# Deferring the attention-times-values step by one unit and re-banking the turned probabilities in the mixer's head-pair pipeline

A Trainium2 kernel in raw Bass, reviewed for correctness before it was run.

## The reference

~~~python
import jax
import jax.numpy as jnp
from jax import lax
import numpy as np
D_MODEL = 1024
BATCH = 1
SEQ = 256
DEPTH = 2
HEAD_DIM = 64
DIL_PATTERNS = ((128, 1), (512, 4), (2048, 16))
DIL_HEADS_PER_GROUP = 4
DIL_HEADS = len(DIL_PATTERNS) * DIL_HEADS_PER_GROUP
DIL_QBLOCK = 64
NA_HEADS = 8
GRID_W = 64
NA_ROWS_MAX = 8
NA_COLS = 16
NA_QCOLS = 16
D_FF = 2816
ROPE_THETA = 10000.0
RMS_EPS = 1e-6
NEG_INF = -1e30
DIL_QKV = 3 * DIL_HEADS * HEAD_DIM
NA_QKV = 3 * NA_HEADS * HEAD_DIM
IN_WIDTH = DIL_QKV + NA_QKV + 2 * D_MODEL
kernel_name = 'hybrid_dilated_neighbourhood_macaron'
def rms_norm(x, g):
    x32 = x.astype(jnp.float32)
    y = x32 * lax.rsqrt(jnp.mean(x32 * x32, axis=-1, keepdims=True) + RMS_EPS)
    return (y * g.astype(jnp.float32)).astype(x.dtype)
def swiglu(x, w_up, w_down):
    gate, up = jnp.split(x @ w_up, 2, axis=-1)
    return (jax.nn.silu(gate) * up) @ w_down
def rotary(t, pos):
    half = HEAD_DIM // 2
    inv_freq = ROPE_THETA ** (-jnp.arange(half, dtype=jnp.float32) / half)
    ang = pos.astype(jnp.float32)[:, None] * inv_freq[None, :]
    cos = jnp.cos(ang).astype(t.dtype)
    sin = jnp.sin(ang).astype(t.dtype)
    t1, t2 = t[..., :half], t[..., half:]
    return jnp.concatenate([t1 * cos - t2 * sin, t2 * cos + t1 * sin], axis=-1)
def dilated_window_attention(q, k, v, dilation, half):
    b, g, s, hd = q.shape
    sub_len = s // dilation
    bq = min(DIL_QBLOCK, sub_len)
    nb = -(-sub_len // bq)
    padded = nb * bq
    nk = bq + 2 * half
    def to_sub(t):
        return t.reshape(b, g, sub_len, dilation, hd).transpose(0, 1, 3, 2, 4)
    qs = jnp.pad(to_sub(q), ((0, 0), (0, 0), (0, 0), (0, padded - sub_len), (0, 0)))
    qs = qs.reshape(b, g, dilation, nb, bq, hd)
    key_idx = np.arange(nb)[:, None] * bq + np.arange(nk)[None, :]
    kpad = ((0, 0), (0, 0), (0, 0), (half, padded - sub_len + half), (0, 0))
    ks = jnp.pad(to_sub(k), kpad)[:, :, :, key_idx]
    vs = jnp.pad(to_sub(v), kpad)[:, :, :, key_idx]
    q_pos = np.arange(nb)[:, None] * bq + np.arange(bq)[None, :]
    k_pos = key_idx - half
    rel = k_pos[:, None, :] - q_pos[:, :, None]
    valid = (np.abs(rel) <= half) & (k_pos[:, None, :] >= 0) & (k_pos[:, None, :] < sub_len)
    scores = jnp.einsum('bgrnqd,bgrnkd->bgrnqk', qs, ks).astype(jnp.float32) * (hd ** -0.5)
    scores = jnp.where(valid, scores, NEG_INF)
    m = jnp.max(scores, axis=-1, keepdims=True)
    p = jnp.exp(scores - m)
    den = jnp.sum(p, axis=-1)
    o = jnp.einsum('bgrnqk,bgrnkd->bgrnqd', p.astype(v.dtype), vs).astype(jnp.float32) / den[..., None]
    lse = m[..., 0] + jnp.log(den)
    o = o.reshape(b, g, dilation, padded, hd)[:, :, :, :sub_len]
    o = o.transpose(0, 1, 3, 2, 4).reshape(b, g, s, hd)
    lse = lse.reshape(b, g, dilation, padded)[..., :sub_len].transpose(0, 1, 3, 2).reshape(b, g, s)
    return o, lse
def neighbourhood_attention(q, k, v, rel_bias):
    b, nh, s, hd = q.shape
    rows = s // GRID_W
    kr = min(NA_ROWS_MAX, rows)
    n_cb = GRID_W // NA_QCOLS
    kcw = 2 * NA_QCOLS
    q_cols = np.arange(GRID_W).reshape(n_cb, NA_QCOLS)
    key_cols = (np.clip(np.arange(n_cb) * NA_QCOLS - NA_QCOLS // 2, 0, GRID_W - kcw)[:, None]
                + np.arange(kcw)[None, :])
    win_lo = np.clip(q_cols - NA_COLS // 2, 0, GRID_W - NA_COLS)
    col_valid = ((key_cols[:, None, :] >= win_lo[:, :, None])
                 & (key_cols[:, None, :] < win_lo[:, :, None] + NA_COLS))
    col_idx = np.clip(key_cols[:, None, :] - q_cols[:, :, None] + NA_COLS - 1, 0, 2 * NA_COLS - 2)
    row_ids = np.arange(rows)
    row_lo = np.clip(row_ids - kr // 2, 0, rows - kr)
    row_idx = row_lo[:, None] + np.arange(kr)[None, :] - row_ids[:, None] + NA_ROWS_MAX - 1
    bias = rel_bias.astype(jnp.float32)[:, row_idx][..., col_idx]
    bias = jnp.where(col_valid[:, :, None, :], bias.transpose(1, 0, 3, 4, 2, 5), NEG_INF)
    kg = k.reshape(b, nh, rows, GRID_W, hd)
    vg = v.reshape(b, nh, rows, GRID_W, hd)
    q_rows = q.reshape(b, nh, rows, n_cb, NA_QCOLS, hd).transpose(2, 0, 1, 3, 4, 5)
    scale = hd ** -0.5
    def one_row(args):
        q_r, lo, bias_r = args
        k_r = lax.dynamic_slice_in_dim(kg, lo, kr, axis=2)[:, :, :, key_cols]
        v_r = lax.dynamic_slice_in_dim(vg, lo, kr, axis=2)[:, :, :, key_cols]
        sc = jnp.einsum('bhcqd,bhrckd->bhcqrk', q_r, k_r).astype(jnp.float32) * scale + bias_r
        p = jax.nn.softmax(sc.reshape(b, nh, n_cb, NA_QCOLS, kr * kcw), axis=-1).reshape(sc.shape)
        return jnp.einsum('bhcqrk,bhrckd->bhcqd', p.astype(v.dtype), v_r)
    out = lax.map(one_row, (q_rows, jnp.asarray(row_lo, dtype=jnp.int32), bias))
    return out.reshape(rows, b, nh, GRID_W, hd).transpose(1, 2, 0, 3, 4).reshape(b, nh, s, hd)
def hybrid_mixer(h, w_in, rel_bias, w_branch_a, w_branch_b, w_out, pos):
    b, s, _ = h.shape
    proj = h @ w_in
    a_qkv = proj[..., :DIL_QKV]
    b_qkv = proj[..., DIL_QKV:DIL_QKV + NA_QKV]
    gate_a, gate_b = jnp.split(jax.nn.sigmoid(proj[..., DIL_QKV + NA_QKV:]), 2, axis=-1)
    def heads(t, n):
        return t.reshape(b, s, n, HEAD_DIM).transpose(0, 2, 1, 3)
    qa, ka, va = (heads(t, DIL_HEADS) for t in jnp.split(a_qkv, 3, axis=-1))
    qa, ka = rotary(qa, pos), rotary(ka, pos)
    outs, lses = [], []
    for gi, (window, dilation) in enumerate(DIL_PATTERNS):
        grp = slice(gi * DIL_HEADS_PER_GROUP, (gi + 1) * DIL_HEADS_PER_GROUP)
        o, lse = dilated_window_attention(qa[:, grp], ka[:, grp], va[:, grp], dilation, (window // 2) // dilation)
        outs.append(o)
        lses.append(lse)
    mix_w = jax.nn.softmax(jnp.stack(lses), axis=0)
    ya = jnp.sum(mix_w[..., None] * jnp.stack(outs), axis=0).astype(h.dtype)
    ya = ya.transpose(0, 2, 1, 3).reshape(b, s, DIL_HEADS_PER_GROUP * HEAD_DIM)
    qb, kb, vb = (heads(t, NA_HEADS) for t in jnp.split(b_qkv, 3, axis=-1))
    yb = neighbourhood_attention(qb, kb, vb, rel_bias)
    yb = yb.transpose(0, 2, 1, 3).reshape(b, s, NA_HEADS * HEAD_DIM)
    merged = gate_a * (ya @ w_branch_a) + gate_b * (yb @ w_branch_b)
    return merged @ w_out
def setup_inputs(seed: int = 0) -> dict:
    key = jax.random.key(seed)
    ks = jax.random.split(key, 14)
    f32 = jnp.float32
    def normal(k, shape, scale):
        return jax.random.normal(k, shape, f32) * scale
    def gain(k, shape):
        return 1.0 + 0.05 * jax.random.normal(k, shape, f32)
    return {
        'x': normal(ks[0], (BATCH, SEQ, D_MODEL), 1.0),
        'ffn1_norm': gain(ks[1], (DEPTH, D_MODEL)),
        'ffn1_w_up': normal(ks[2], (DEPTH, D_MODEL, 2 * D_FF), D_MODEL ** -0.5),
        'ffn1_w_down': normal(ks[3], (DEPTH, D_FF, D_MODEL), D_FF ** -0.5),
        'mix_norm': gain(ks[4], (DEPTH, D_MODEL)),
        'w_in': normal(ks[5], (DEPTH, D_MODEL, IN_WIDTH), D_MODEL ** -0.5),
        'na_rel_bias': normal(ks[6], (DEPTH, NA_HEADS, 2 * NA_ROWS_MAX - 1, 2 * NA_COLS - 1), 0.1),
        'w_branch_a': normal(ks[7], (DEPTH, DIL_HEADS_PER_GROUP * HEAD_DIM, D_MODEL), (DIL_HEADS_PER_GROUP * HEAD_DIM) ** -0.5),
        'w_branch_b': normal(ks[8], (DEPTH, NA_HEADS * HEAD_DIM, D_MODEL), (NA_HEADS * HEAD_DIM) ** -0.5),
        'w_out': normal(ks[9], (DEPTH, D_MODEL, D_MODEL), D_MODEL ** -0.5),
        'ffn2_norm': gain(ks[10], (DEPTH, D_MODEL)),
        'ffn2_w_up': normal(ks[11], (DEPTH, D_MODEL, 2 * D_FF), D_MODEL ** -0.5),
        'ffn2_w_down': normal(ks[12], (DEPTH, D_FF, D_MODEL), D_FF ** -0.5),
        'final_norm': gain(ks[13], (D_MODEL,)),
    }
def reference(x, ffn1_norm, ffn1_w_up, ffn1_w_down, mix_norm, w_in, na_rel_bias, w_branch_a,
              w_branch_b, w_out, ffn2_norm, ffn2_w_up, ffn2_w_down, final_norm):
    pos = jnp.arange(x.shape[1])
    for l in range(DEPTH):
        x = x + 0.5 * swiglu(rms_norm(x, ffn1_norm[l]), ffn1_w_up[l], ffn1_w_down[l])
        x = x + hybrid_mixer(rms_norm(x, mix_norm[l]), w_in[l], na_rel_bias[l], w_branch_a[l],
                             w_branch_b[l], w_out[l], pos)
        x = x + 0.5 * swiglu(rms_norm(x, ffn2_norm[l]), ffn2_w_up[l], ffn2_w_down[l])
    return rms_norm(x, final_norm)
_drawn_inputs = setup_inputs
def setup_inputs(seed=0):
    import zlib
    import numpy as np
    out = dict(_drawn_inputs(seed))
    spreads = {}
    factors = {'mix_norm': 3.63, 'na_rel_bias': 3.984}
    for name, (base, spread) in spreads.items():
        noise = np.random.default_rng([zlib.crc32(name.encode()), seed]).standard_normal(out[name].shape)
        drawn = base * np.exp(spread * noise) if base else spread * noise
        out[name] = jnp.asarray(drawn.astype(out[name].dtype))
    for name, factor in factors.items():
        out[name] = (out[name] * factor).astype(out[name].dtype)
    return out
~~~

## The kernel before

This version passed the check below.

Parts that the change does not touch are left out, as marked.

~~~python
from contextlib import ExitStack
import concourse.bass as bass
import numpy as np
from concourse import mybir
ALU = mybir.AluOpType
ACT = mybir.ActivationFunctionType
F32 = mybir.dt.float32
F32R = mybir.dt.float32r
BF16 = mybir.dt.bfloat16
P = 128
SEQ = 256
TT = SEQ // P
D = 1024
KT = D // P
DEPTH = 2
D_FF = 2816
HD = 64
HALF = HD // 2
DIL_PATTERNS = ((128, 1), (512, 4), (2048, 16))
GROUPS = len(DIL_PATTERNS)
GROUP_HEADS = 4
DIL_HEADS = GROUPS * GROUP_HEADS
NA_HEADS = 8
HEADS = DIL_HEADS + NA_HEADS
GRID_W = 64
NA_COLS = 16
REL_ROWS, REL_COLS = 15, 31
DIL_W = DIL_HEADS * HD
STRIDE = DIL_PATTERNS[1][1]
RUN = SEQ // STRIDE
assert all(d % STRIDE == 0 for _, d in DIL_PATTERNS[1:]) and P % RUN == 0
NA_W = NA_HEADS * HD
NA_AT = 3 * DIL_W
GATE_AT = NA_AT + 3 * NA_W
EPS = 1e-6
NEG_INF = -1e30
NB = 512
GAP = 1920
UNIT = 2048
RING = 3
FC = 256
CHUNKS = D_FF // FC
F_UNITS = 3 * CHUNKS
M_UNITS = 30
L_UNITS = 2 * F_UNITS + M_UNITS
F1_AT, M_AT, F2_AT = 0, F_UNITS, F_UNITS + M_UNITS
assert F_UNITS % RING == 0 and M_UNITS % RING == 0
PHASES = 3
PAIRS = HEADS // 2
DIL_PAIRS = DIL_HEADS // 2
NA_BLOCKS = GRID_W // NA_COLS
NA_KCOLS = 2 * NA_COLS
ROWS_N = SEQ // GRID_W
NA_KEYS = ROWS_N * NA_KCOLS
NA_Q = SEQ // NA_BLOCKS
REL_SPAN = 2 * ROWS_N - 1
STRIP = (REL_SPAN - 1) * REL_COLS + NA_KCOLS + NA_COLS
NA_KINDS = 3
KIND = (0, 1, 1, 2)
assert NA_COLS * NA_HEADS == P and NA_KEYS == P and 2 * NA_Q == P and NA_BLOCKS == 2 * TT
V_AT, VC_AT, NQ_AT, G_AT, BA_AT, BB_AT, O_AT = 6, 8, 9, 15, 23, 24, 26
PROJ_CHUNKS = 12
QK_CHUNKS = (0, 1, 2, 5, 6)
Y_AT = 22
C_MASK = 0
C_BLOCK = C_MASK + TT * SEQ
C_NAMASK = C_BLOCK + (GROUPS - 1) * P
C_COS = C_NAMASK + GRID_W
C_SIN = C_COS + TT * HALF
C_IDENT = C_SIN + TT * HALF
C_ALL = C_IDENT + P
def chunk_steps(i):
    if i < 4:
        return (2 * i, 2 * i + 1)
    if i == 4:
        return (VC_AT,)
    return (NQ_AT + 2 * (i - 5), NQ_AT + 2 * (i - 5) + 1)
def step_chunk(m):
    for i in range(PROJ_CHUNKS):
        if m in chunk_steps(i):
            return i, chunk_steps(i).index(m)
    return None, 0
def pair_step(p):
    return NQ_AT + p if p < DIL_PAIRS else G_AT + 1 + p - DIL_PAIRS
def step_pair(m):
    for p in range(PAIRS):
        if pair_step(p) == m:
            return p
    return None
def build(nc, x_in, gains, w_up, w_down, w_in, rel_bias, w_a, w_b, w_out, consts, out):
    bias_rows = nc.dram_tensor("bias_rows", [DEPTH, P, NA_HEADS, TT, NA_KEYS], F32, kind="Internal").ap()
    bias_strips = nc.dram_tensor("bias_strips", [DEPTH, P, STRIP], F32, kind="Internal").ap()
    bias_kinds = nc.dram_tensor("bias_kinds", [P, NA_KINDS, DEPTH, REL_SPAN * NA_KCOLS], F32, kind="Internal").ap()
    v_rows = nc.dram_tensor("v_rows", [DEPTH, SEQ, NA_W], F32, kind="Internal").ap()
    with ExitStack() as ctx:
        def sb(name, shape, dt=F32):
            return ctx.enter_context(nc.sbuf_tensor(name, shape, dt))
        def sem(name):
            return ctx.enter_context(nc.semaphore(name))
# ... lines 100 to 105 left out
        a_both = sb("a_both", [P, KT, 2, SEQ], F32R)
        qT = sb("qT", [P, PAIRS, SEQ])
        kT = sb("kT", [P, PAIRS, SEQ])
        v = sb("v", [P, TT, DIL_W])
        v_near = sb("v_near", [P, NA_BLOCKS, NA_W])
# ... lines 111 to 115 left out
        probs = sb("probs", [P, 2, TT, SEQ])
        probsT = sb("probsT", [P, 2, TT, SEQ])
        o_dil = sb("o_dil", [P, DIL_HEADS, TT, HD])
        y = sb("y", [P, TT, GROUP_HEADS * HD + NA_W])
        yT_hi = sb("yT_hi", [P, 6, SEQ], F32R)
        yT_lo = sb("yT_lo", [P, 6, SEQ], F32R)
        top = sb("top", [P, HEADS, TT])
        neg_top = sb("neg_top", [P, HEADS, TT])
        den = sb("den", [P, HEADS, TT])
        rden = sb("rden", [P, 2, TT])
        mix = sb("mix", [P, 5, GROUP_HEADS * TT])
# ... lines 127 to 145 left out
        u_low, u_sum, tanh_u, v_low = (blocks(flat_gates, 4 + i) for i in range(4))
        flat_probsT = probsT[:, :, :, :].rearrange("p a t k -> p (a t k)")
        hT, half_rstd_rows = blocks(flat_probsT, 0), flat_probsT[:, NB:NB + SEQ]
        last_hT_hi, last_hT_lo = yT_hi[:, 0:2, :], yT_lo[:, 0:2, :]
# ... lines 150 to 157 left out
        sin = cst[:, C_SIN:C_IDENT].rearrange("p (t d) -> p t d", t=TT)
        ident = cst[:, C_IDENT:C_ALL]
        mean_sq4, rstd, half_rstd, half_rstd2, minus_half, eps4 = (stat[:, i, :] for i in range(6))
        half_sums = stat[:, 6:8, :]
        banks = [ctx.enter_context(nc.psum_tensor(f"banks{i}", [P, 2, NB], F32)) for i in range(4)]
        bank = [banks[i // 2][:, i % 2, :] for i in range(8)]
        U_BANKS, V_BANKS = banks[0], banks[1]
        TR = (2, 3, 4, 6)
        ROWS = 7
        ACC = ((4, 5), (6, 7))
        PROJ = ((0, 1), (4, 5))
        SC = (6, 7)
        PT, OB = (2, 3), 3
        YT = (6, 7, 2)
        BANK_A = ((0, 1), (6, 7))
        BANK_B = ((4, 2), (5, 3))
        MT = (0, 1)
        x_loaded = [sem(f"x_loaded{g}") for g in range(4)]
        ident_loaded = sem("ident_loaded")
        warm_set = sem("warm_set")
        consts_loaded = sem("consts_loaded")
        gain_loaded = sem("gain_loaded")
        gain_rows_loaded = sem("gain_rows_loaded")
        gain_turned = sem("gain_turned")
        gainT_ready = sem("gainT_ready")
# ... lines 183 to 231 left out
        exp_done = sem("exp_done")
        probsT_done = sem("probsT_done")
        probsT_read = sem("probsT_read")
        pv_done = sem("pv_done")
        rden_done = sem("rden_done")
        o_read = sem("o_read")
        mix_chain = sem("mix_chain")
        mix_exp_in = sem("mix_exp_in")
# ... lines 240 to 258 left out
        GROUP_END = ((0, 0), (0, 1), (1, 0), (1, 1))
        LAST = DEPTH * PHASES
        def groups(ph):
            return GROUP_END if ph == LAST else GROUP4
        def residues(rows):
            return rows.rearrange("(j r) d -> r j d", r=STRIDE)
        def stream_part(tile, r):
            at = r * RUN % P
            return tile[at:at + RUN, r * RUN // P, :]
        def yT_parts(yT, j):
            src = bank[YT[j]][:, :].rearrange("p (f s) -> p f s", f=2)
            if j == 0:
                return [(yT[:, 0:2, :], src)]
            return [(by_residue(yT[:, 2 * j + f, :]), by_block(src[:, f, :])) for f in range(2)]
        def keys(h):
            return SEQ if h < GROUP_HEADS else P
        def first_key_col(c):
            return min(max(c * NA_COLS - NA_COLS // 2, 0), GRID_W - NA_KCOLS)
        def by_block(flat):
            return flat.rearrange("p (c g s) -> p g c s", c=NA_BLOCKS, s=NA_COLS // STRIDE)
        def by_residue(flat):
            return flat.rearrange("p (g c s) -> p g c s", c=NA_BLOCKS, s=NA_COLS // STRIDE)
        def unit_used(eng, l, at, u, c=None):
            n = l * L_UNITS + at + u + 1 + RING
            eng.wait_ge(split_free, n if c is None else n + c * 3)
        def load_x(eng, g):
            t, n = GROUP4[g]
            runs = x[:, t, n * NB:(n + 1) * NB]
            for i in range(P // RUN):
# ... lines 288 to 406 left out
        def _(pool):
# ... lines 408 to 442 left out
            for i in range(NA_KINDS):
                part = kinds[:, i, :, :, :].rearrange("p l d k -> p (l d) k")
                more = na_mask[:, i, :].unsqueeze(1).to_broadcast([P, DEPTH * REL_SPAN, NA_KCOLS])
                pool.tensor_tensor(part, part, more, ALU.add).then_inc(kinds_masked, 1)
            pool.wait_ge(kinds_masked, NA_KINDS)
            pool.dma_start(bias_kinds.rearrange("p i l y -> p (i l y)"),
# ... lines 449 to 463 left out
            for l in range(DEPTH):
# ... lines 465 to 472 left out
                pool.wait_ge(mix_ready, l + 1)
                pool.wait_ge(o_read, l * PAIRS + DIL_PAIRS)
                oh = o_dil[:, :, :, :].rearrange("p h t d -> p (h t) d")
                wts = mix_d[:, :, :].rearrange("p g j -> p (g j)").unsqueeze(2).to_broadcast([P, DIL_HEADS * TT, HD])
# ... lines 477 to 490 left out
        def _(act):
            act.dma_start(ident, consts[:, C_IDENT:C_ALL]).then_inc(ident_loaded, 16)
            act.dma_start(gain_rows[0:DEPTH * PHASES * KT, :],
                          gains[0:LAST, :].rearrange("g (k p) -> (g k) p", p=P)).then_inc(gain_rows_loaded, 16)
            load_x(act, 1)
            def hi(l, at, u, c=None):
                slot = (at + u) % RING
                n = l * L_UNITS + at + u
# ... lines 499 to 588 left out
            def mixer(l):
                ph = l * PHASES + 1
                input_begin(l, ph, M_AT)
                for m in range(M_UNITS):
# ... lines 593 to 596 left out
                    i, _ = step_chunk(m - 1)
                    if i is not None and chunk_steps(i)[-1] == m - 1:
                        if 1 <= i < GROUPS or i == 5:
                            act.wait_ge(rope_done, (l * GROUPS + min(i, GROUPS)) * 2)
                        if i in (6, 7):
                            act.wait_ge(qkT_done, l * 5 + i - 2)
                        for t in range(TT):
# ... lines 604 to 620 left out
                            act.activation(dst, src[:, 0:w], ACT.Copy, scale=rstd[:, t:t + 1]).then_inc(proj_read, 1)
                    p = step_pair(m)
                    if p is not None:
                        for hh in range(2):
                            h = 2 * p + hh
                            act.wait_ge(neg_top_done, l * HEADS + h + 1)
                            for t in range(TT):
                                part = probs[:, hh, t, 0:keys(h)]
                                e = act.activation(part, part, ACT.Exp,
                                                   bias=neg_top[:, h, t:t + 1], accum_out=den[:, h, t:t + 1])
                            e.then_inc(exp_done, 1)
                    for j, i in enumerate(QK_CHUNKS):
                        if m == chunk_steps(i)[-1] + 2:
                            act.wait_ge(qkT_done, l * 5 + j + 1)
                            for s in range(2):
                                ft = bank[PROJ[i % 2][s]][:, :].rearrange("p (f s) -> p f s", f=2)
                                if i < GROUPS:
                                    dst = (qT, kT)[s][:, 2 * i:2 * i + 2, :]
                                else:
                                    at = DIL_PAIRS + 2 * s
                                    dst = (qT, kT)[i - 5][:, at:at + 2, :]
                                is_q = (i < GROUPS and s == 0) or i == 5
                                if i == 5:
                                    for f in range(2):
                                        turned = act.activation(by_block(dst[:, f, :]), by_residue(ft[:, f, :]), ACT.Copy,
                                                                scale=HD ** -0.5)
                                    turned.then_inc(qkT_read, 1)
                                    continue
                                act.activation(dst, ft, ACT.Copy, scale=HD ** -0.5 if is_q else 1.0).then_inc(qkT_read, 1)
                    if m == pair_step(DIL_PAIRS - 1) + 1:
                        act.wait_ge(mix_exp_in, l + 1)
                        act.activation(mix_e[:, :, :], mix_d[:, :, :], ACT.Exp).then_inc(mix_exp, 1)
                    if m == Y_AT:
                        for j in range(3):
                            act.wait_ge(yT_done, l * 3 + j + 1)
                            for dst, src in yT_parts(yT_hi, j):
                                half = act.activation(dst, src, ACT.Copy)
                            half.then_inc(yT_hi_done, 1)
                    if m == O_AT - 1:
                        for g, (t, n) in enumerate(GROUP4):
                            act.wait_ge(mT_done, l * 4 + g + 1)
                            act.activation(a_hi[:, 4 * n:4 * n + 4, t * P:(t + 1) * P],
                                           bank[MT[g % 2]][:, :].rearrange("p (k s) -> p k s", k=4),
                                           ACT.Copy).then_inc(mT_hi, 1)
            def first_quarter_hi(q):
                act.wait_ge((first_arrived, part_arrived[0])[q], 16)
                part = slice(q * NB, (q + 1) * NB)
                act.activation(w_hi[0][:, part], raw[0][:, part], ACT.Copy).then_inc(part_hi, 1)
            def first_hi(a, h):
                act.wait_ge(part_arrived[2 * a + h], 32)
# ... lines 671 to 701 left out
        def _(dve):
            dve.memset(warm[:, :], 0.0).then_inc(warm_set, 1)
            for i in range(2 * RING):
                dve.memset(credits[:, i:i + 1], 0.0).then_inc((lo_done, split_free)[i % 2], 1)
            def lo(l, at, u, c=None):
                slot = (at + u) % RING
                n = l * L_UNITS + at + u
                if c is not None:
                    n = n + c * 3
                dve.wait_ge(hi_done, n + 1)
                dve.tensor_tensor(w_lo[slot][:, :], raw[slot][:, :], w_hi[slot][:, :].bitcast(F32),
                                  ALU.subtract).then_inc(lo_done, 1)
            def update(l, ph, end, g):
# ... lines 715 to 717 left out
                else:
                    unit_used(dve, l, end, -1)
                part = x[:, t, n * NB:(n + 1) * NB]
                factor = 0.5 if (ph - 1) % PHASES == 1 else half_rstd[:, t:t + 1]
                dve.scalar_tensor_tensor(part, bank[ACC[t][n]][:, :], factor, part, ALU.mult, ALU.add).then_inc(x_updated, 1)
            def scaled(g):
                t, n = groups(LAST)[g]
# ... lines 725 to 748 left out
            def end_groups(l):
                dve.wait_ge(gain_loaded, 16)
                for t in range(TT):
# ... lines 752 to 759 left out
                    dve.wait_ge(xg_ready, 2 * t + 2)
                    dve.tensor_scalar(xg[:, t, :], xg[:, t, :], rstd[:, t:t + 1], None, ALU.mult).then_inc(result_ready, 1)
            def next_lo(l, f, at):
                if f == 0 or l < DEPTH - 1:
# ... lines 764 to 819 left out
                turned = qk_rot.rearrange("p t (h s d) -> p t h s d", h=8, s=2)
                c = cos.unsqueeze(2).to_broadcast([P, TT, 8, HALF])
                s = sin.unsqueeze(2).to_broadcast([P, TT, 8, HALF])
                dve.wait_ge(proj_read, l * 16 + 2 * i + 2)
                if i >= 1:
                    dve.wait_ge(qkT_done, l * 5 + i)
                for j, (half, turn) in enumerate(((0, c), (1, s), (1, c), (0, s))):
                    dve.tensor_tensor(rope_tmp[:, j], heads[:, :, :, half, :], turn, ALU.mult).then_inc(rope_part, 1)
                for half, op in ((0, ALU.subtract), (1, ALU.add)):
                    dve.wait_ge(rope_part, l * 12 + 4 * i + 2 * half + 2)
                    dve.tensor_tensor(turned[:, :, :, half, :], rope_tmp[:, 2 * half], rope_tmp[:, 2 * half + 1],
                                      op).then_inc(rope_done, 1)
            def probs_turned(l, h):
                dve.wait_ge(probsT_done, l * HEADS + h + 1)
                if h >= 2:
                    dve.wait_ge(pv_done, l * HEADS + h - 1)
                kts = keys(h) // P
                dve.tensor_copy(probsT[:, h % 2, 0:kts, :],
                                bank[PT[h % 2]][:, 0:kts * SEQ].rearrange("p (k q) -> p k q", k=kts)).then_inc(probsT_read, 1)
            def masked(l, h):
                hh = h % 2
                dve.wait_ge(scores_done, l * HEADS + h + 1)
                if h >= 2:
                    dve.wait_ge(probsT_done, l * HEADS + h - 1)
                dve.memset(wait_carrier[:, :], 0.0)
                for t in range(TT):
                    sc = bank[SC[hh]][:, t * SEQ:t * SEQ + keys(h)]
                    to = probs[:, hh, t, 0:keys(h)]
                    if h < GROUP_HEADS:
                        more = near_mask[:, t, :]
                    elif h < DIL_HEADS:
# ... lines 851 to 854 left out
                        to = to.rearrange("p (r j) -> p r j", r=STRIDE)
                    r = dve.tensor_tensor_reduce(to, sc, more, 1.0, -3.0e38, ALU.add, ALU.max, top[:, h, t:t + 1])
                r.then_inc(scores_read, 1)
                dve.wait_ge(scores_read, l * HEADS + h + 1)
                dve.tensor_scalar(neg_top[:, h, :], top[:, h, :], -1.0, None, ALU.mult).then_inc(neg_top_done, 1)
            def products_read(l, p):
                src = bank[OB][:, 0:2 * TT * HD].rearrange("p (h t d) -> p h t d", h=2, t=TT)
                if p < DIL_PAIRS:
                    dve.wait_ge(pv_done, l * HEADS + 2 * p + 2)
                    dve.tensor_copy(o_dil[:, 2 * p:2 * p + 2, :, :], src).then_inc(o_read, 1)
                    return
                j = p - DIL_PAIRS
                dve.reciprocal(rden[:, :, :], den[:, 2 * p:2 * p + 2, :]).then_inc(rden_done, 1)
                dve.wait_ge(rden_done, l * (PAIRS - DIL_PAIRS) + j + 1)
                dve.wait_ge(pv_done, l * HEADS + 2 * p + 2)
                at = GROUP_HEADS * HD + 2 * j * HD
                dst = y[:, :, at:at + 2 * HD].rearrange("p t (h d) -> p h t d", h=2)
                dve.tensor_tensor(dst, src, rden[:, :, :].unsqueeze(3).to_broadcast([P, 2, TT, HD]),
                                  ALU.mult).then_inc(o_read, 1)
            def mix_weights(l):
                n = [0]
                tops = top[:, 0:DIL_HEADS, :].rearrange("p (g h) t -> p g (h t)", g=GROUPS)
                dens = den[:, 0:DIL_HEADS, :].rearrange("p (g h) t -> p g (h t)", g=GROUPS)
                def chained(ins):
                    ins.then_inc(mix_chain, 1)
# ... lines 880 to 894 left out
            def merge(l):
                dve.wait_ge(a_read, l * 4 + 4)
                for g, (t, n) in enumerate(GROUP4):
# ... lines 898 to 904 left out
                                             bank[BANK_B[t][n]][:, :], ALU.add, ALU.mult).then_inc(b_read, 1)
                    if g >= 2:
                        merged_lo(l, g - 2)
                    dve.wait_ge(b_read, l * 4 + g + 1)
                    part = merged[:, t, n * NB:(n + 1) * NB]
                    dve.tensor_tensor(part, part, from_b, ALU.add).then_inc(merged_done, 1)
            def mixer(l):
                ph = l * PHASES + 1
                input_groups(l, ph, M_AT)
                dve.wait_ge(consts_loaded, 16)
                for m in range(M_UNITS):
                    p = step_pair(m)
                    before = step_pair(m - 1)
                    for hh in range(2):
                        if before is not None:
                            probs_turned(l, 2 * before + hh)
                    for hh in range(2):
                        if p is not None:
                            if p == DIL_PAIRS and hh == 0:
                                dve.wait_ge(bias_loaded, (l + 1) * 16)
                            masked(l, 2 * p + hh)
                    if m == O_AT - 1:
                        merge(l)
                    if 0 < m < M_UNITS - 1:
                        lo(l, M_AT, m + 2)
                    if m == O_AT - 1:
                        merged_lo(l, 2)
                        merged_lo(l, 3)
                    if m in (2, 4, 6):
                        rope(l, m // 2 - 1)
                    if before is not None:
                        products_read(l, before)
                    if before == DIL_PAIRS - 1:
                        mix_weights(l)
                    if m == Y_AT:
                        for j in range(3):
                            dve.wait_ge(yT_hi_done, l * 3 + j + 1)
                            for (dst, src), (upper, _) in zip(yT_parts(yT_lo, j), yT_parts(yT_hi, j)):
                                half = dve.tensor_tensor(dst, src, upper.bitcast(F32), ALU.subtract)
                            half.then_inc(yT_lo_done, 1)
                    if m == BA_AT:
                        dve.wait_ge(gates_done, l * 8 + 8)
                        for g, (t, n) in enumerate(GROUP4):
                            if g < 3:
                                dve.wait_ge(a_done, l * 3 + g + 1)
# ... lines 950 to 960 left out
            def first_quarter_lo(q):
                dve.wait_ge(part_hi, q + 1)
                part = slice(q * NB, (q + 1) * NB)
                dve.tensor_tensor(w_lo[0][:, part], raw[0][:, part], w_hi[0][:, part].bitcast(F32),
                                  ALU.subtract).then_inc(part_lo, 1)
            def first_lo(a, h):
                part = slice(h * D, (h + 1) * D)
                if h == 0:
                    dve.wait_ge(part_hi, 3)
                else:
                    dve.wait_ge(hi_done, a + 1)
                half = dve.tensor_tensor(w_lo[a][:, part], raw[a][:, part], w_hi[a][:, part].bitcast(F32), ALU.subtract)
                half.then_inc(part_lo if h == 0 else lo_done, 1)
            dve.wait_ge(gain_turned, 1)
# ... lines 975 to 991 left out
        def _(pe):
            def product(dst, s_hi, s_lo, m_hi, m_lo, start, stop):
                pe.matmul(dst, s_hi, m_hi, start=start, stop=False)
                pe.matmul(dst, s_hi, m_lo, start=False, stop=False)
                return pe.matmul(dst, s_lo, m_hi, start=False, stop=stop)
            def split_ready(l, at, u, c=None):
                n = l * L_UNITS + at + u
                if c is not None:
                    n = n + c * 3
                pe.wait_ge(lo_done, n + 1 + RING)
            def cols(slot, t, a, dst, start, stop, js=range(4), nk=4):
                w = UNIT // nk
                for j in js:
                    k = nk * a + j
                    mm = product(dst[:, 0:w], a_hi[:, k, t * P:(t + 1) * P], a_lo[:, k, t * P:(t + 1) * P],
                                 w_hi[slot][:, j * w:(j + 1) * w], w_lo[slot][:, j * w:(j + 1) * w],
                                 start and j == 0, stop and j == nk - 1)
                return mm
            def rows(slot, s_hi, s_lo, k0, t, n, dst, start, stop):
# ... lines 1011 to 1018 left out
            def input_transposes(ph, g):
                t, n = GROUP4[g]
                x_ready(pe, ph, g)
                for j in range(4):
                    c = n * NB + j * P
                    tr = pe.transpose(bank[TR[g]][:, j * P:(j + 1) * P], x[:, t, c:c + P], ident)
                tr.then_inc(xT_done, 1)
            def input_products(l, ph, at, part):
                for a in range(2):
                    split_ready(l, at, a)
                    for t in range(TT):
# ... lines 1030 to 1033 left out
                        part(a, t, (2, 3))
            def up(slot, pair, ks, between=None, blocks=(0, 1)):
                for b in blocks:
                    if b == 1 and between is not None:
# ... lines 1038 to 1048 left out
            FIRST, SECOND = range(0, KT // 2), range(KT // 2, KT)
            def turn_rows(l, ph):
                pe.wait_ge(rstd_ready, ph + 1)
                for t in range(TT):
                    tr = pe.transpose(bank[ROWS][:, t * P:(t + 1) * P], half_rstd[:, t:t + 1].to_broadcast([P, P]), ident)
                tr.then_inc(rows_turned, 1)
            def first_products(l, ph, at):
                if ph == 0:
# ... lines 1057 to 1127 left out
            def qk_transposes(l, j, i):
# ... lines 1129 to 1134 left out
                for f in range(4):
                    for t in range(TT):
                        at = (f % 2) * SEQ + t * P
                        tr = pe.transpose(bank[PROJ[i % 2][f // 2]][:, at:at + P], src[:, t, f * P:(f + 1) * P], ident)
                tr.then_inc(qkT_done, 1)
            def scores(l, p):
                if p >= DIL_PAIRS:
                    for c in range(NA_BLOCKS):
                        t, b = c // 2, c % 2
                        s0 = first_key_col(c) // STRIDE
                        for hh in range(2):
                            rows_ = slice(hh * HD, (hh + 1) * HD)
                            near = kT[rows_, p, :].rearrange("p (g s) -> p g s", s=RUN // ROWS_N)
                            mm = pe.matmul(bank[SC[hh]][b * NA_Q:(b + 1) * NA_Q, t * SEQ:t * SEQ + NA_KEYS],
                                           qT[rows_, p, c * NA_Q:(c + 1) * NA_Q],
                                           near[:, :, s0:s0 + NA_KCOLS // STRIDE], start=True, stop=True)
# ... lines 1151 to 1153 left out
                for t in range(TT):
                    for hh in range(2):
                        h = 2 * p + hh
                        rows_ = slice(hh * HD, (hh + 1) * HD)
                        k0 = t * P if keys(h) == P else 0
                        mm = pe.matmul(bank[SC[hh]][:, t * SEQ:t * SEQ + keys(h)], qT[rows_, p, t * P:(t + 1) * P],
                                       kT[rows_, p, k0:k0 + keys(h)], start=True, stop=True)
                        if t == TT - 1:
                            mm.then_inc(scores_done, 1)
            def turn_probs(l, h):
                pe.wait_ge(exp_done, l * HEADS + h + 1)
                if h >= 2:
                    pe.wait_ge(probsT_read, l * HEADS + h - 1)
                if h % 2 == 1 and h >= 2:
                    pe.wait_ge(o_read, l * PAIRS + h // 2)
                for k in range(keys(h) // P):
                    for t in range(TT):
                        part = probs[:, h % 2, t, k * P:(k + 1) * P]
                        tr = pe.transpose(bank[PT[h % 2]][:, k * SEQ + t * P:k * SEQ + (t + 1) * P], part, ident)
                tr.then_inc(probsT_done, 1)
            def times_v(l, h):
                p, hh = h // 2, h % 2
                if hh == 0:
                    pe.wait_ge(probsT_read, l * HEADS + h + 2)
                    if p < DIL_PAIRS:
                        pe.wait_ge(proj_read, l * 16 + 10)
                    else:
                        pe.wait_ge(v_near_loaded, (l + 1) * 16 * NA_BLOCKS)
                if p >= DIL_PAIRS:
                    d0 = (h - DIL_HEADS) * HD
                    for c in range(NA_BLOCKS):
                        t, b = c // 2, c % 2
                        at = (hh * TT + t) * HD
                        mm = pe.matmul(bank[OB][b * NA_Q:(b + 1) * NA_Q, at:at + HD],
                                       probsT[:, hh, 0, c * NA_Q:(c + 1) * NA_Q], v_near[:, c, d0:d0 + HD],
                                       start=True, stop=True)
                    mm.then_inc(pv_done, 1)
                    return
                for t in range(TT):
                    kts = range(TT) if keys(h) == SEQ else (t,)
                    at = (hh * TT + t) * HD
                    for k in kts:
                        for b in range(2):
                            q0 = t * P + b * NA_Q
                            mm = pe.matmul(bank[OB][b * NA_Q:(b + 1) * NA_Q, at:at + HD], probsT[:, hh, k - kts[0], q0:q0 + NA_Q],
                                           v[:, k, h * HD:(h + 1) * HD], start=k == kts[0], stop=k == kts[-1])
                mm.then_inc(pv_done, 1)
            def mixer(l):
                ph = l * PHASES + 1
# ... lines 1203 to 1210 left out
                def merged_transposes(g):
                    t, n = GROUP4[g]
                    pe.wait_ge(merged_done, l * 4 + g + 1)
                    if g >= 2:
                        pe.wait_ge(mT_lo, l * 4 + g - 1)
                    for j in range(4):
                        c = n * NB + j * P
                        tr = pe.transpose(bank[MT[g % 2]][:, j * P:(j + 1) * P], merged[:, t, c:c + P], ident)
                    tr.then_inc(mT_done, 1)
                input_products(l, ph, M_AT, first_chunk)
                for m in range(2, O_AT):
                    slot = (M_AT + m) % RING
                    p, before = step_pair(m), step_pair(m - 1)
                    if m == Y_AT:
                        pe.wait_ge(y_dil_done, l + 1)
                        pe.wait_ge(o_read, l * PAIRS + PAIRS)
                        for j in range(3):
                            for f in range(2):
                                for t in range(TT):
                                    at = f * SEQ + t * P
                                    c = (2 * j + f) * P
                                    tr = pe.transpose(bank[YT[j]][:, at:at + P], y[:, t, c:c + P], ident)
                            tr.then_inc(yT_done, 1)
                    i, a = step_chunk(m)
                    if i is not None:
                        if a == 0 and i >= 2:
                            if i - 2 in QK_CHUNKS:
                                pe.wait_ge(qkT_read, l * 10 + 2 * QK_CHUNKS.index(i - 2) + 2)
# ... lines 1239 to 1245 left out
                        for t in range(TT):
                            if t == 1:
                                for j, turned in enumerate(QK_CHUNKS):
                                    if m == chunk_steps(turned)[-1] + 2:
                                        qk_transposes(l, j, turned)
                            for q in range(2):
                                js = range(q * nk // 2, (q + 1) * nk // 2)
                                mm = cols(slot, t, a, bank[PROJ[i % 2][t]], a == 0, last, js, nk)
                                if q == 1 and t == 1:
                                    mm.then_inc(split_free, 1)
                                elif q == 1 and last:
                                    mm.then_inc(proj_done, 1)
                                if (t, q) == (0, 0):
                                    if p is not None:
                                        pe.wait_ge(qkT_read, l * 10 + (2 * (p // 2) + 2 if p < DIL_PAIRS else 10))
                                        if p >= 1:
                                            pe.wait_ge(scores_read, l * HEADS + 2 * p)
                                        scores(l, p)
                                    if before is not None:
                                        turn_probs(l, 2 * before)
                                        turn_probs(l, 2 * before + 1)
                                if (t, q) == (1, 0) and before is not None:
                                    times_v(l, 2 * before)
                                    times_v(l, 2 * before + 1)
                    elif m == BA_AT:
                        split_ready(l, M_AT, m)
                        pe.wait_ge(yT_lo_done, l * 3 + 3)
                        pe.wait_ge(gates_done, l * 8 + 6)
                        for g, (t, n) in enumerate(GROUP4):
                            mm = rows(slot, yT_hi, yT_lo, 0, t, n, bank[BANK_A[t][n]], True, True)
                            mm.then_inc(a_done if g < 3 else split_free, 1)
                    else:
                        split_ready(l, M_AT, m)
                        if m == BB_AT:
                            pe.wait_ge(gates_done, l * 8 + 8)
                        last = m == BB_AT + 1
                        for g, (t, n) in enumerate(GROUP4):
                            if last and g == 3:
                                merged_transposes(0)
                            mm = rows(slot, yT_hi, yT_lo, 2 * (m - BB_AT) + 2, t, n, bank[BANK_B[t][n]], not last, last)
                            if g == 3:
                                mm.then_inc(split_free, 1)
# ... lines 1288 to 1293 left out
                for j in range(2):
                    split_ready(l, M_AT, O_AT + j)
                    for g in (0, 2, 1, 3) if j == 0 else range(4):
                        t, n = GROUP4[g]
                        if j == 0 and n == 0:
                            pe.wait_ge(mT_lo, l * 4 + t + 1)
                        mm = group(j, g, j == 0, False)
# ... lines 1301 to 1319 left out
            pe.wait_ge(gain_rows_loaded, 16)
            pe.transpose(bank[5][:, 0:LAST * KT], gain_rows[0:LAST * KT, :], ident[0:LAST * KT, 0:LAST * KT]).then_inc(gain_turned, 1)
            input_transposes(0, 0)
            for l in range(DEPTH):
# ... lines 1324 to 1326 left out
_INS = ["ffn1_w_up", "ffn1_w_down", "ffn2_w_up", "ffn2_w_down", "w_in", "na_rel_bias", "w_branch_a", "w_branch_b", "w_out"]
def _constants():
    pos = np.arange(SEQ).reshape(RUN, STRIDE).T.reshape(-1)
    rel = pos[None, :] - pos[:, None]
    parts = []
    for g, (window, dilation) in enumerate(DIL_PATTERNS):
# ... lines 1333 to 1350 left out
def kernel(**inputs):
# ... lines 1352 to 1359 left out
    ap = {name: nc.dram_tensor(f"{name}_dram", a.shape, F32, kind="ExternalInput").ap() for name, a in arrays.items()}
    out = nc.dram_tensor("out_dram", (SEQ, D), F32, kind="ExternalOutput").ap()
# ... lines 1362 to 1366 left out
~~~

## The change

The mixer's head pairs now run one stage deeper. For pairs 1 to 8 the product with V and its evacuation move one unit later, so the tensor engine need not wait within a unit for the probabilities it has just turned. Narrow-key pairs turn both heads into the two halves of one PSUM bank and evacuate them with a single copy, which leaves the other bank to the outputs. Pairs 0 and 9 keep the old timing, and the mixing weights move one unit later along with pair 5.

~~~diff
--- before.py
+++ after.py
@@ -81,8 +81,11 @@
             return i, chunk_steps(i).index(m)
     return None, 0
 def pair_step(p):
     return NQ_AT + p if p < DIL_PAIRS else G_AT + 1 + p - DIL_PAIRS
+def late_pair(m):
+    p = step_pair(m - 2)
+    return None if p in (0, PAIRS - 1) else p
 def step_pair(m):
     for p in range(PAIRS):
         if pair_step(p) == m:
             return p
@@ -166,9 +169,9 @@
         ROWS = 7
         ACC = ((4, 5), (6, 7))
         PROJ = ((0, 1), (4, 5))
         SC = (6, 7)
-        PT, OB = (2, 3), 3
+        PT, OB = 2, 3
         YT = (6, 7, 2)
         BANK_A = ((0, 1), (6, 7))
         BANK_B = ((4, 2), (5, 3))
         MT = (0, 1)
@@ -271,8 +274,12 @@
                 return [(yT[:, 0:2, :], src)]
             return [(by_residue(yT[:, 2 * j + f, :]), by_block(src[:, f, :])) for f in range(2)]
         def keys(h):
             return SEQ if h < GROUP_HEADS else P
+        def turned_bank(h):
+            if keys(h) == SEQ:
+                return bank[PT + h % 2][:, 0:SEQ * TT]
+            return bank[PT][:, h % 2 * SEQ:(h % 2 + 1) * SEQ]
         def first_key_col(c):
             return min(max(c * NA_COLS - NA_COLS // 2, 0), GRID_W - NA_KCOLS)
         def by_block(flat):
             return flat.rearrange("p (c g s) -> p g c s", c=NA_BLOCKS, s=NA_COLS // STRIDE)
@@ -646,9 +653,9 @@
                                                                 scale=HD ** -0.5)
                                     turned.then_inc(qkT_read, 1)
                                     continue
                                 act.activation(dst, ft, ACT.Copy, scale=HD ** -0.5 if is_q else 1.0).then_inc(qkT_read, 1)
-                    if m == pair_step(DIL_PAIRS - 1) + 1:
+                    if m == pair_step(DIL_PAIRS - 1) + 2:
                         act.wait_ge(mix_exp_in, l + 1)
                         act.activation(mix_e[:, :, :], mix_d[:, :, :], ACT.Exp).then_inc(mix_exp, 1)
                     if m == Y_AT:
                         for j in range(3):
@@ -828,15 +835,21 @@
                 for half, op in ((0, ALU.subtract), (1, ALU.add)):
                     dve.wait_ge(rope_part, l * 12 + 4 * i + 2 * half + 2)
                     dve.tensor_tensor(turned[:, :, :, half, :], rope_tmp[:, 2 * half], rope_tmp[:, 2 * half + 1],
                                       op).then_inc(rope_done, 1)
-            def probs_turned(l, h):
-                dve.wait_ge(probsT_done, l * HEADS + h + 1)
-                if h >= 2:
-                    dve.wait_ge(pv_done, l * HEADS + h - 1)
-                kts = keys(h) // P
-                dve.tensor_copy(probsT[:, h % 2, 0:kts, :],
-                                bank[PT[h % 2]][:, 0:kts * SEQ].rearrange("p (k q) -> p k q", k=kts)).then_inc(probsT_read, 1)
+            def probs_turned(l, p):
+                h = 2 * p
+                if keys(h) == SEQ:
+                    for hh in range(2):
+                        dve.wait_ge(probsT_done, l * HEADS + h + hh + 1)
+                        if p >= 1:
+                            dve.wait_ge(pv_done, l * HEADS + h + hh - 1)
+                        dve.tensor_copy(probsT[:, hh, :, :],
+                                        turned_bank(h + hh).rearrange("p (k q) -> p k q", k=TT)).then_inc(probsT_read, 1)
+                    return
+                dve.wait_ge(probsT_done, l * HEADS + h + 2)
+                dve.wait_ge(pv_done, l * HEADS + h)
+                dve.tensor_copy(probsT[:, :, 0, :], bank[PT][:, :].rearrange("p (h q) -> p h q", h=2)).then_inc(probsT_read, 2)
             def masked(l, h):
                 hh = h % 2
                 dve.wait_ge(scores_done, l * HEADS + h + 1)
                 if h >= 2:
@@ -863,8 +876,9 @@
                     dve.wait_ge(pv_done, l * HEADS + 2 * p + 2)
                     dve.tensor_copy(o_dil[:, 2 * p:2 * p + 2, :, :], src).then_inc(o_read, 1)
                     return
                 j = p - DIL_PAIRS
+                dve.wait_ge(o_read, l * PAIRS + p)
                 dve.reciprocal(rden[:, :, :], den[:, 2 * p:2 * p + 2, :]).then_inc(rden_done, 1)
                 dve.wait_ge(rden_done, l * (PAIRS - DIL_PAIRS) + j + 1)
                 dve.wait_ge(pv_done, l * HEADS + 2 * p + 2)
                 at = GROUP_HEADS * HD + 2 * j * HD
@@ -913,17 +927,18 @@
                 input_groups(l, ph, M_AT)
                 dve.wait_ge(consts_loaded, 16)
                 for m in range(M_UNITS):
                     p = step_pair(m)
-                    before = step_pair(m - 1)
-                    for hh in range(2):
-                        if before is not None:
-                            probs_turned(l, 2 * before + hh)
+                    before, late = step_pair(m - 1), late_pair(m)
+                    if before is not None:
+                        probs_turned(l, before)
                     for hh in range(2):
                         if p is not None:
                             if p == DIL_PAIRS and hh == 0:
                                 dve.wait_ge(bias_loaded, (l + 1) * 16)
                             masked(l, 2 * p + hh)
+                    if late is not None:
+                        products_read(l, late)
                     if m == O_AT - 1:
                         merge(l)
                     if 0 < m < M_UNITS - 1:
                         lo(l, M_AT, m + 2)
@@ -931,11 +946,11 @@
                         merged_lo(l, 2)
                         merged_lo(l, 3)
                     if m in (2, 4, 6):
                         rope(l, m // 2 - 1)
-                    if before is not None:
+                    if before in (0, PAIRS - 1):
                         products_read(l, before)
-                    if before == DIL_PAIRS - 1:
+                    if late == DIL_PAIRS - 1:
                         mix_weights(l)
                     if m == Y_AT:
                         for j in range(3):
                             dve.wait_ge(yT_hi_done, l * 3 + j + 1)
@@ -1162,20 +1177,22 @@
                             mm.then_inc(scores_done, 1)
             def turn_probs(l, h):
                 pe.wait_ge(exp_done, l * HEADS + h + 1)
                 if h >= 2:
-                    pe.wait_ge(probsT_read, l * HEADS + h - 1)
-                if h % 2 == 1 and h >= 2:
-                    pe.wait_ge(o_read, l * PAIRS + h // 2)
+                    pe.wait_ge(probsT_read, l * HEADS + h // 2 * 2)
+                if h == 3:
+                    pe.wait_ge(o_read, l * PAIRS + 1)
                 for k in range(keys(h) // P):
                     for t in range(TT):
                         part = probs[:, h % 2, t, k * P:(k + 1) * P]
-                        tr = pe.transpose(bank[PT[h % 2]][:, k * SEQ + t * P:k * SEQ + (t + 1) * P], part, ident)
+                        tr = pe.transpose(turned_bank(h)[:, k * SEQ + t * P:k * SEQ + (t + 1) * P], part, ident)
                 tr.then_inc(probsT_done, 1)
             def times_v(l, h):
                 p, hh = h // 2, h % 2
                 if hh == 0:
                     pe.wait_ge(probsT_read, l * HEADS + h + 2)
+                    if p >= 1:
+                        pe.wait_ge(o_read, l * PAIRS + p)
                     if p < DIL_PAIRS:
                         pe.wait_ge(proj_read, l * 16 + 10)
                     else:
                         pe.wait_ge(v_near_loaded, (l + 1) * 16 * NA_BLOCKS)
@@ -1219,9 +1236,9 @@
                     tr.then_inc(mT_done, 1)
                 input_products(l, ph, M_AT, first_chunk)
                 for m in range(2, O_AT):
                     slot = (M_AT + m) % RING
-                    p, before = step_pair(m), step_pair(m - 1)
+                    p, before, late = step_pair(m), step_pair(m - 1), late_pair(m)
                     if m == Y_AT:
                         pe.wait_ge(y_dil_done, l + 1)
                         pe.wait_ge(o_read, l * PAIRS + PAIRS)
                         for j in range(3):
@@ -1255,17 +1272,20 @@
                                     mm.then_inc(split_free, 1)
                                 elif q == 1 and last:
                                     mm.then_inc(proj_done, 1)
                                 if (t, q) == (0, 0):
+                                    if late is not None:
+                                        times_v(l, 2 * late)
+                                        times_v(l, 2 * late + 1)
                                     if p is not None:
                                         pe.wait_ge(qkT_read, l * 10 + (2 * (p // 2) + 2 if p < DIL_PAIRS else 10))
                                         if p >= 1:
                                             pe.wait_ge(scores_read, l * HEADS + 2 * p)
                                         scores(l, p)
                                     if before is not None:
                                         turn_probs(l, 2 * before)
                                         turn_probs(l, 2 * before + 1)
-                                if (t, q) == (1, 0) and before is not None:
+                                if (t, q) == (1, 0) and before in (0, PAIRS - 1):
                                     times_v(l, 2 * before)
                                     times_v(l, 2 * before + 1)
                     elif m == BA_AT:
                         split_ready(l, M_AT, m)
~~~

## The check

The check is the build for the chip, then a run in the instruction-level simulator with its race detector on. The run must end, and the outputs must be finite and agree with the reference within bounds. The ways it can end:

A. it passes
B. a data race: two accesses to the same memory (SBUF, PSUM or DRAM) that nothing orders, a PSUM bank conflict among them
C. a semaphore race: a wait that different increments can meet, or an increment or clear that is not ordered with a wait and can change what the wait sees
D. deadlock or hang: instructions wait on each other for ever, whether the build finds the cycle, the simulator stops, or the run times out
E. NaN or inf turns up in an output or on the way
F. wrong values: finite, but they differ from the reference by more than the check allows
G. a read of memory that was never written or still holds another tile's data, or an access out of bounds
H. the build refuses the kernel: no space, an operand or instruction that the hardware rules do not allow, or a check of the builder such as low-precision accumulation
I. the chip stops the program with an error

## The review, before the run

**Schedule.** Pairs 0–5 score at steps 9–14 and pairs 6–9 at 16–19. `late_pair(m)` gives pairs 1–5 at m=12–16 and pairs 6–8 at m=18–20. Pair 0 is multiplied at m=10 and pair 9 at m=20 through `before in (0, PAIRS - 1)`. Every pair is handled once, in order, on both PE and DVE, so `pv_done` and `o_read` still count pairs in sequence. All these steps lie in PE's projection branch.

**Bank 2 (turned probabilities).** For pairs 2–9, heads 2p and 2p+1 fill columns 0–255 and 256–511.
- DVE reads the whole bank only after `probsT_done >= l*HEADS + h + 2`, so PE is not still writing it.
- The next pair's transposes wait for `probsT_read >= l*HEADS + h // 2 * 2`, which means the previous pair was copied out.
- At the wide-to-narrow switch, `turn_probs(4)` waits for 4, so both copies of pair 1 are done.
- All 512 columns are written before the read.

**Bank 3 (outputs, plus wide odd heads).**
- Head 3's transpose waits for `o_read` 1, when pair 0's products have been read.
- `times_v(2)` waits for `probsT_read` 4, so head 3 has left the bank, and for `o_read` 1.
- Later pairs wait for `o_read >= l*PAIRS + p`, which replaces the wait removed from odd heads in `turn_probs`.
- The Y transposes into bank 2 wait for `o_read` 10. That follows pair 9's copy in DVE order.

**probsT.** Narrow pairs wait for `pv_done >= l*HEADS + h`, so all earlier heads have been multiplied. Pair 1 keeps the per-head waits, 1 and 2.

**Deadlock.** At step m, PE runs `times_v(late)`, `scores(p)`, `turn_probs(before)`. DVE runs `probs_turned(before)`, `masked(p)`, `products_read(late)`, `lo`.
- Of DVE's work, `times_v(late)` needs only that of m−1 or earlier.
- `probs_turned(before)` needs `times_v(late)`, which PE issues before the transposes.
- The tightest step is m=20. `times_v(16)` and `times_v(17)` raise `pv_done` to 18, and the transposes of 18 and 19 follow. DVE copies pair 9, then reads pair 8 and raises `o_read` to 9. PE's `times_v(18)` waits for exactly that, and DVE does it before `lo`. There is no cycle.

**Mixing weights.** ACT's exponential moves to m=16 and DVE's `mix_weights` runs at `late == DIL_PAIRS - 1`, also m=16. ACT first runs pair 6's exponentials, which need `neg_top_done` from `masked(12)` and `masked(13)`. DVE does those before `mix_weights`. Pool's result is needed only at step 22.

**den and rden.** The reciprocal reads `den` after `probs_turned` of that pair, which is ordered behind `exp_done` through PE. Pairs 8 and 9 are now read in the same step. The new `dve.wait_ge(o_read, l * PAIRS + p)` keeps the second reciprocal from overwriting `rden` too early. At p=6 its value is met by pair 5.

**probs and scores.** `masked` still waits for the transpose of head h−2, and scores for `scores_read` 2p. These are unchanged and still satisfiable.

**Shapes.** `probsT[:, :, 0, :]` and the rearranged bank are both [128, 2, 256] fp32. `turned_bank` for wide heads is 512 columns, split k=2. The arithmetic is unchanged.

**Least trusted place.** `.then_inc(probsT_read, 2)` sits on a vector instruction. Every other compute increment shown is 1, and the credit setup uses several memsets of 1 each. The Trainium skill's main page says compute semaphores go up by 1, so a builder might refuse this. The counts themselves agree: both kinds of wait fall on pair boundaries, and 2×20 increments accumulate over the layers. Nothing shown enforces a limit of 1. A smaller risk is a left-out line still indexing `PT` as a tuple, but both visible uses were converted.

Chances: A 0.74, B 0.05, C 0.02, D 0.04, E 0.01, F 0.02, G 0.01, H 0.09, I 0.02.

Forecast: A.

## The result

The version passed the check. It also gave the right result on a Trainium2 chip.

## An earlier try

An earlier version of this change failed with a data race:

~~~text
RaceCondition: Single-core race (core 0)
WRITE(rden) without proper synchronization with prior op READ(rden) which is DVE instruction #338, but this WRITE is only synchronized with DVE instructions through #337.
Prior Instruction I-2712 : DVE TensorTensor wait:S[pv_done]>=18 out=[dt.float32@y_set+512:[[1536, 128], [64, 2], [768, 2], [1, 64]]] in=[dt.float32@banks1_set+512:[[1024, 128], [1, 256]], dt.float32@rden_set:[[4, 128], [1, 4], [0, 64]]] op=AluOpType.mult  update:S[o_read]++1
Current Instruction I-2715 : DVE Reciprocal out=[dt.float32@rden_set:[[4, 128], [1, 4]]] in=[dt.float32@den_set+36:[[40, 128], [1, 4]]]  update:S[rden_done]++1
~~~

From that version to this one:

~~~diff
--- before.py
+++ after.py
@@ -871,18 +871,19 @@
                 dve.wait_ge(scores_read, l * HEADS + h + 1)
                 dve.tensor_scalar(neg_top[:, h, :], top[:, h, :], -1.0, None, ALU.mult).then_inc(neg_top_done, 1)
             def products_read(l, p):
                 src = bank[OB][:, 0:2 * TT * HD].rearrange("p (h t d) -> p h t d", h=2, t=TT)
                 if p < DIL_PAIRS:
                     dve.wait_ge(pv_done, l * HEADS + 2 * p + 2)
                     dve.tensor_copy(o_dil[:, 2 * p:2 * p + 2, :, :], src).then_inc(o_read, 1)
                     return
                 j = p - DIL_PAIRS
+                dve.wait_ge(o_read, l * PAIRS + p)
                 dve.reciprocal(rden[:, :, :], den[:, 2 * p:2 * p + 2, :]).then_inc(rden_done, 1)
                 dve.wait_ge(rden_done, l * (PAIRS - DIL_PAIRS) + j + 1)
                 dve.wait_ge(pv_done, l * HEADS + 2 * p + 2)
                 at = GROUP_HEADS * HD + 2 * j * HD
                 dst = y[:, :, at:at + 2 * HD].rearrange("p t (h d) -> p h t d", h=2)
                 dve.tensor_tensor(dst, src, rden[:, :, :].unsqueeze(3).to_broadcast([P, 2, TT, HD]),
                                   ALU.mult).then_inc(o_read, 1)
             def mix_weights(l):
                 n = [0]
~~~

## Which parts matter

Each of these was run through the same check:

- the change without its part at lines 926 to 1168 (from `if m == O_AT - 1:`) of the kernel before: deadlocked ("DeadlockException: Deadlock detected! / simulate(): machine quiescent with 51 timeline(s) still parked — deadlock: /   core 0 I-1120: parked on DeviceAcquire { device: Engine { engine: Activation, component: WAIT_STAGE }, role: OTHER, parts: DeviceParts { mask: 65535, mode: 0 } }")

## Why

**rden: the place the runs decide.** The earlier try differs from the passing version by one line, `dve.wait_ge(o_read, l * PAIRS + p)`. Its report pairs a TensorTensor waiting for `S[pv_done]>=18` with a Reciprocal reading `den_set+36`. With l = 0, 18 is 2·8+2, so the reader of `rden` is pair 8. Element 36 is head 18 at two values per head, so the writer is pair 9.

The old schedule ordered the two through PE. `turn_probs` of an odd head waited for `o_read >= l*PAIRS + h // 2`, which is 9 for head 19, and DVE then waited for that head's `probsT_done` before its next reciprocal. The change keeps that wait for head 3 only.

Pairs 7 and 8 still have a path. At m=19, PE's `times_v(14)` waits for `o_read` 7 before the transposes that `probs_turned` waits for. At m=20, `times_v(16)` likewise waits for 8.

Pair 9 has none, because pairs 8 and 9 are read in the same step and the `pv_done` wait comes after the reciprocal. Program order on DVE did not satisfy the detector. The added wait asks for `o_read` 9, which pair 8's multiply posts.

**Place of the mixing weights.** The version without the part at lines 926 to 1168 deadlocked. It puts `products_read` and `mix_weights` back on `before`, and restores the old `turn_probs` waits. ACT keeps its exponential at `pair_step(DIL_PAIRS - 1) + 2`, which is m=16.

In ACT's code order, the m=16 wait for `neg_top_done` of head 12 stands before that exponential. In DVE's order, `mix_weights` then stands at m=15, before `masked(12)` at m=16. If `mix_weights` waits for `mix_exp`, DVE waits for ACT and ACT waits for DVE. That wait is in left-out lines, so the cycle is inferred. The message names only a parked Activation WAIT_STAGE, and the run removed several edits together.

In the passing version `masked` precedes `mix_weights` within m=16, so ACT is fed first.

**Bank 3.** For pairs 2 and later it holds outputs only. `times_v` waits for `o_read >= l*PAIRS + p` before writing pair p. Its `probsT_read` wait would not do, since DVE posts that in `probs_turned` and, except at pair 6, reads the previous pair's outputs later in the same step. Without the new wait the next product could overwrite bank 3 under the read (not run).

**Bank 2.** One copy takes both narrow heads, so it waits for `probsT_done >= l * HEADS + h + 2`. Waiting for h+1 would let PE transpose the second head while DVE reads the bank (not run). The next pair's transposes wait for a `probsT_read` count of `h // 2 * 2` within the layer, a pair boundary.

**probsT.** The joint copy waits for `pv_done >= l * HEADS + h`, so both previous heads have been multiplied. PE issues those products before the new transposes, so this wait closes no cycle.

**Increment of 2.** The build and the simulator accepted `.then_inc(probsT_read, 2)`. It keeps 20 counts per layer.

**Not settled.** No run isolates the new `times_v` wait or the bank layout. Waits in left-out lines were not checked.

## On a chip

The version gave the right result on a Trainium2 chip, which agrees with the simulator's run. In general the Trainium skill's page "PSUM — Partial Sum Buffer" says two engines on one bank and quadrant at once raise an error and can corrupt data; here the semaphores on banks 2 and 3 keep PE and DVE apart, which rests on the code shown.

## The review in hindsight

The forecast was right. The step that decided it was noticing that "Pairs 8 and 9 are now read in the same step" and tying this to the new `o_read` wait before the reciprocal. The earlier try shows that exactly this pair of accesses raced without the line.

The second sound step was the order check on the mixing weights, that DVE runs `masked(12)` and `masked(13)` before `mix_weights`. The run that put DVE's `products_read` and `mix_weights` and the `turn_probs` waits back to the old form deadlocked, which fits that reasoning.

The weaker point is the ranking. The least trusted place was given to `.then_inc(probsT_read, 2)` with 0.09 on a build refusal, a rule the skill's main page states but the build did not enforce. The runs show that `rden` was a sensitive place and suggest, by inference, that the agreement between ACT's and DVE's steps was another.

## What to carry to other kernels

When a wait is removed because its buffer has moved, list what else it ordered: the odd heads' `o_read` wait guarded bank 3 and also kept `rden` from an early overwrite. Where a deferred stage meets an undeferred one in the same step, a small scratch tile can be reused with no round trip between, and the race detector counts write after read on one engine too. When work shared by two engines moves by a step, move it on both sides and check code order within the step; here a version with ACT's side moved and DVE's put back, among other edits, deadlocked.
